# Start-up of the first FFN: slot use of the split modulation weights beside the early weight tiles

A Trainium2 kernel in Tile, reviewed for correctness before it was run.

## The reference

~~~python
import jax, jax.numpy as jnp
from jax import lax
import numpy as np
D_MODEL = 1024
BATCH = 1
SEQ = 512
DEPTH = 1
CTX_LEN = 256
GRID_W = 64
EPS = 1e-6
N_MOD = 9
D_FF = 2816
M_HEADS = 4
M_HD = 128
M_W = M_HEADS * M_HD
CONV_W = 3
CHUNK = 128
POOL_WINDOWS = (2, 4, 8, 16)
POOL_GROUPS = len(POOL_WINDOWS)
POOL_W = 512
POOL_GW = POOL_W // POOL_GROUPS
MIX_W = M_W + POOL_W
M_COLS = 3 * M_W + 4 * M_HEADS
IN_COLS = M_COLS + POOL_W
kernel_name = 'hybrid_mlstm_pool_macaron_dit'
def rmsnorm(x, g):
    xf = x.astype(jnp.float32)
    y = xf * lax.rsqrt(jnp.mean(xf * xf, axis=-1, keepdims=True) + EPS)
    return (y * g.astype(jnp.float32)).astype(x.dtype)
def ada_in(x, mod, j, g):
    return rmsnorm(x, g) * (1 + mod[:, 3 * j + 1, None]) + mod[:, 3 * j, None]
def ada_out(x, z, mod, j, g, res_w):
    return x + res_w * mod[:, 3 * j + 2, None] * rmsnorm(z, g)
def swiglu(y, w_in, w_out):
    a, b = jnp.split(y @ w_in, 2, axis=-1)
    return (jax.nn.silu(a) * b) @ w_out
def centred_mean(u, win, axis):
    n = u.shape[axis]
    lo, hi = win // 2, win - 1 - win // 2
    pad = [(0, 0)] * u.ndim
    pad[axis] = (lo + 1, hi)
    s = jnp.cumsum(jnp.pad(u.astype(jnp.float32), pad), axis=axis)
    tot = lax.slice_in_dim(s, win, win + n, axis=axis) - lax.slice_in_dim(s, 0, n, axis=axis)
    t = jnp.arange(n)
    cnt = (jnp.minimum(t + hi, n - 1) - jnp.maximum(t - lo, 0) + 1).astype(jnp.float32)
    shape = [1] * u.ndim
    shape[axis] = n
    return (tot / cnt.reshape(shape)).astype(u.dtype)
def pool_mixer(u, w_pool, pool_scale, on_grid):
    bsz, n, _ = u.shape
    outs = []
    for gi, win in enumerate(POOL_WINDOWS):
        ug = u[..., gi * POOL_GW:(gi + 1) * POOL_GW]
        if on_grid:
            rows = n // GRID_W
            ug2 = ug.reshape(bsz, rows, GRID_W, POOL_GW)
            pg = centred_mean(centred_mean(ug2, win, 2), win, 1).reshape(bsz, n, POOL_GW)
        else:
            pg = centred_mean(ug, win, 1)
        outs.append(pg - ug)
    d = jnp.stack(outs, axis=2)
    y = jnp.einsum('bngc,gcd->bngd', d, w_pool).reshape(bsz, n, POOL_W)
    return y * pool_scale
def short_conv(u, w, b):
    n = u.shape[1]
    h = CONV_W // 2
    up = jnp.pad(u, ((0, 0), (h, h), (0, 0)))
    out = b
    for j in range(CONV_W):
        out = out + up[:, j:j + n] * w[j]
    return out
def mlstm_inputs(p, conv_w, conv_b, w_q, w_k, i_bias, f_bias):
    bsz, n, _ = p.shape
    u = jax.nn.silu(short_conv(p[..., :M_W], conv_w, conv_b)).reshape(bsz, n, M_HEADS, M_HD)
    q = jnp.einsum('bnhd,hde->bhne', u, w_q).astype(jnp.float32)
    k = jnp.einsum('bnhd,hde->bhne', u, w_k).astype(jnp.float32)
    v = p[..., M_W:2 * M_W].reshape(bsz, n, M_HEADS, M_HD).transpose(0, 2, 1, 3).astype(jnp.float32)
    g0 = 3 * M_W
    ig = (p[..., g0:g0 + 2 * M_HEADS].reshape(bsz, n, 2, M_HEADS) + i_bias).astype(jnp.float32)
    fg = (p[..., g0 + 2 * M_HEADS:M_COLS].reshape(bsz, n, 2, M_HEADS) + f_bias).astype(jnp.float32)
    return q, k, v, ig.transpose(2, 0, 3, 1), fg.transpose(2, 0, 3, 1)
def mlstm_chunkwise(q, k, v, i_pre, f_pre):
    bsz, nh, t_len, dk = q.shape
    nc = t_len // CHUNK
    q = q.reshape(bsz, nh, nc, CHUNK, dk)
    k = k.reshape(bsz, nh, nc, CHUNK, dk) * (dk ** -0.5)
    v = v.reshape(bsz, nh, nc, CHUNK, dk)
    ip = i_pre.reshape(bsz, nh, nc, CHUNK)
    b = jnp.cumsum(jax.nn.log_sigmoid(f_pre).reshape(bsz, nh, nc, CHUNK), axis=-1)
    g = b[..., -1]
    a = g[..., None] - b + ip
    m_loc = jnp.max(a, axis=-1)
    wk = jnp.exp(a - m_loc[..., None])[..., None] * k
    ckv = jnp.einsum('bhclk,bhclv->bhckv', wk, v)
    cn = jnp.sum(wk, axis=3)
    def step(carry, inp):
        c_st, n_st, m_st = carry
        g_c, m_c, ckv_c, cn_c = inp
        m_new = jnp.maximum(g_c + m_st, m_c)
        a_old = jnp.exp(g_c + m_st - m_new)
        a_new = jnp.exp(m_c - m_new)
        c_new = a_old[..., None, None] * c_st + a_new[..., None, None] * ckv_c
        n_new = a_old[..., None] * n_st + a_new[..., None] * cn_c
        return (c_new, n_new, m_new), (c_st, n_st, m_st)
    init = (jnp.zeros((bsz, nh, dk, dk), jnp.float32), jnp.zeros((bsz, nh, dk), jnp.float32),
            jnp.zeros((bsz, nh), jnp.float32))
    xs = (jnp.moveaxis(g, -1, 0), jnp.moveaxis(m_loc, -1, 0), jnp.moveaxis(ckv, 2, 0), jnp.moveaxis(cn, 2, 0))
    _, (c_in, n_in, m_in) = lax.scan(step, init, xs)
    c_in = jnp.moveaxis(c_in, 0, 2)
    n_in = jnp.moveaxis(n_in, 0, 2)
    m_in = jnp.moveaxis(m_in, 0, -1)
    mask = jnp.tril(jnp.ones((CHUNK, CHUNK), dtype=bool))
    dmat = jnp.where(mask, b[..., :, None] - b[..., None, :] + ip[..., None, :], -jnp.inf)
    inter = b + m_in[..., None]
    m_t = jnp.maximum(jnp.max(dmat, axis=-1), inter)
    s = jnp.einsum('bhctk,bhcsk->bhcts', q, k) * jnp.exp(dmat - m_t[..., None])
    w_inter = jnp.exp(inter - m_t)
    num = w_inter[..., None] * jnp.einsum('bhctk,bhckv->bhctv', q, c_in) + jnp.einsum('bhcts,bhcsv->bhctv', s, v)
    den = w_inter * jnp.einsum('bhctk,bhck->bhct', q, n_in) + jnp.sum(s, axis=-1)
    h = num / jnp.maximum(jnp.abs(den), jnp.exp(-m_t))[..., None]
    return h.reshape(bsz, nh, t_len, dk)
def mlstm_bidir(p_lat, p_ctx, conv_w, conv_b, w_q, w_k, i_bias, f_bias):
    ql, kl, vl, il, fl = mlstm_inputs(p_lat, conv_w, conv_b, w_q, w_k, i_bias, f_bias)
    qc, kc, vc, ic, fc = mlstm_inputs(p_ctx, conv_w, conv_b, w_q, w_k, i_bias, f_bias)
    lc = qc.shape[2]
    cat = lambda a, b: jnp.concatenate([a, b], axis=2)
    rev = lambda a: jnp.flip(a, axis=2)
    h_f = mlstm_chunkwise(cat(qc, ql), cat(kc, kl), cat(vc, vl), cat(ic[0], il[0]), cat(fc[0], fl[0]))
    h_b = mlstm_chunkwise(cat(rev(qc), rev(ql)), cat(rev(kc), rev(kl)), cat(rev(vc), rev(vl)),
                          cat(rev(ic[1]), rev(il[1])), cat(rev(fc[1]), rev(fl[1])))
    h_lat = h_f[:, :, lc:] + rev(h_b[:, :, lc:])
    h_ctx = h_f[:, :, :lc] + rev(h_b[:, :, :lc])
    return h_lat, h_ctx
def mlstm_out(h, o, g):
    bsz, _, n, _ = h.shape
    h = h.transpose(0, 2, 1, 3)
    h = h * lax.rsqrt(jnp.mean(h * h, axis=-1, keepdims=True) + EPS) * g.reshape(M_HEADS, M_HD).astype(jnp.float32)
    return (h.reshape(bsz, n, M_W) * jax.nn.sigmoid(o.astype(jnp.float32))).astype(o.dtype)
def setup_inputs(seed: int = 0) -> dict:
    key = jax.random.key(seed)
    ks = jax.random.split(key, 24)
    nrm = lambda k, shape, s: jax.random.normal(k, shape, jnp.float32) * s
    f_base = jnp.linspace(3.0, 6.0, M_HEADS, dtype=jnp.float32)
    return {
        'x': nrm(ks[0], (BATCH, SEQ, D_MODEL), 1.0),
        'c': nrm(ks[1], (BATCH, D_MODEL), 1.0),
        'ctx': nrm(ks[2], (BATCH, CTX_LEN, D_MODEL), 1.0),
        'c_ctx': nrm(ks[3], (D_MODEL,), 1.0),
        'w_mod': nrm(ks[4], (DEPTH, D_MODEL, N_MOD * D_MODEL), D_MODEL ** -0.5),
        'b_mod': nrm(ks[5], (DEPTH, N_MOD * D_MODEL), 0.02),
        'norm_pre': 1.0 + nrm(ks[6], (DEPTH, 3, D_MODEL), 0.05),
        'norm_post': 1.0 + nrm(ks[7], (DEPTH, 3, D_MODEL), 0.05),
        'ffn_w_in': nrm(ks[8], (DEPTH, 2, D_MODEL, 2 * D_FF), D_MODEL ** -0.5),
        'ffn_w_out': nrm(ks[9], (DEPTH, 2, D_FF, D_MODEL), D_FF ** -0.5),
        'w_in': nrm(ks[10], (DEPTH, D_MODEL, IN_COLS), D_MODEL ** -0.5),
        'w_out': nrm(ks[11], (DEPTH, MIX_W, D_MODEL), MIX_W ** -0.5),
        'conv_w': nrm(ks[12], (DEPTH, CONV_W, M_W), CONV_W ** -0.5),
        'conv_b': nrm(ks[13], (DEPTH, M_W), 0.02),
        'w_q': nrm(ks[14], (DEPTH, M_HEADS, M_HD, M_HD), M_HD ** -0.5),
        'w_k': nrm(ks[15], (DEPTH, M_HEADS, M_HD, M_HD), M_HD ** -0.5),
        'i_bias': nrm(ks[16], (DEPTH, 2, M_HEADS), 0.1),
        'f_bias': f_base + nrm(ks[17], (DEPTH, 2, M_HEADS), 0.1),
        'head_norm': 1.0 + nrm(ks[18], (DEPTH, M_W), 0.05),
        'pool_w': nrm(ks[19], (DEPTH, POOL_GROUPS, POOL_GW, POOL_GW), POOL_GW ** -0.5),
        'pool_scale': 1.0 + nrm(ks[20], (DEPTH, POOL_W), 0.1),
    }
def reference(x, c, ctx, c_ctx, w_mod, b_mod, norm_pre, norm_post, ffn_w_in, ffn_w_out, w_in, w_out,
              conv_w, conv_b, w_q, w_k, i_bias, f_bias, head_norm, pool_w, pool_scale):
    sc = jax.nn.silu(c)
    scc = jax.nn.silu(c_ctx)[None]
    xc = ctx
    for l in range(DEPTH):
        ctx_out = l < DEPTH - 1
        mod = (sc @ w_mod[l] + b_mod[l]).reshape(-1, N_MOD, D_MODEL)
        modc = (scc @ w_mod[l] + b_mod[l]).reshape(1, N_MOD, D_MODEL)
        x = ada_out(x, swiglu(ada_in(x, mod, 0, norm_pre[l, 0]), ffn_w_in[l, 0], ffn_w_out[l, 0]),
                    mod, 0, norm_post[l, 0], 0.5)
        xc = ada_out(xc, swiglu(ada_in(xc, modc, 0, norm_pre[l, 0]), ffn_w_in[l, 0], ffn_w_out[l, 0]),
                     modc, 0, norm_post[l, 0], 0.5)
        p = ada_in(x, mod, 1, norm_pre[l, 1]) @ w_in[l]
        pc = ada_in(xc, modc, 1, norm_pre[l, 1]) @ (w_in[l] if ctx_out else w_in[l, :, :M_COLS])
        h_lat, h_ctx = mlstm_bidir(p[..., :M_COLS], pc[..., :M_COLS], conv_w[l], conv_b[l],
                                   w_q[l], w_k[l], i_bias[l], f_bias[l])
        mix = jnp.concatenate([mlstm_out(h_lat, p[..., 2 * M_W:3 * M_W], head_norm[l]),
                               pool_mixer(p[..., M_COLS:], pool_w[l], pool_scale[l], True)], axis=-1)
        x = ada_out(x, mix @ w_out[l], mod, 1, norm_post[l, 1], 1.0)
        if ctx_out:
            mixc = jnp.concatenate([mlstm_out(h_ctx, pc[..., 2 * M_W:3 * M_W], head_norm[l]),
                                    pool_mixer(pc[..., M_COLS:], pool_w[l], pool_scale[l], False)], axis=-1)
            xc = ada_out(xc, mixc @ w_out[l], modc, 1, norm_post[l, 1], 1.0)
        x = ada_out(x, swiglu(ada_in(x, mod, 2, norm_pre[l, 2]), ffn_w_in[l, 1], ffn_w_out[l, 1]),
                    mod, 2, norm_post[l, 2], 0.5)
        if ctx_out:
            xc = ada_out(xc, swiglu(ada_in(xc, modc, 2, norm_pre[l, 2]), ffn_w_in[l, 1], ffn_w_out[l, 1]),
                         modc, 2, norm_post[l, 2], 0.5)
    return x
_drawn_inputs = setup_inputs
def setup_inputs(seed=0):
    import zlib
    import numpy as np
    out = dict(_drawn_inputs(seed))
    spreads = {}
    factors = {'conv_b': 4.894, 'i_bias': 8.0, 'head_norm': 4.97}
    for name, (base, spread) in spreads.items():
        noise = np.random.default_rng([zlib.crc32(name.encode()), seed]).standard_normal(out[name].shape)
        drawn = base * np.exp(spread * noise) if base else spread * noise
        out[name] = __import__('jax').numpy.asarray(drawn.astype(out[name].dtype))
    for name, factor in factors.items():
        out[name] = (out[name] * factor).astype(out[name].dtype)
    return out
~~~

## The kernel before

This version deadlocked:

~~~text
DeadlockException: Deadlock detected!
Tile pa_751 (needed by I-753, InstMatmult from kernel.py::67) is waiting for a slot of tag 'a' of pool 'ps_a' (bufs=4); all of that tag's slots are held by pa_254, pa_255, pa_256, pa_257.
Tile winh_516 (needed by I-518, InstTensorCopy from kernel.py::63) is waiting for a slot of tag 'win' of pool 'wpool' (bufs=8); all of that tag's slots are held by winh_338, winh_344, winh_452, winh_458, winl_339, winl_345, winl_453, winl_459.
Tile raw_626 (needed by I-627, InstDMACopy from kernel.py::279) is waiting for a slot of tag 'raw' (without tag= or offset=, a tile's tag is its name) of pool 'rpool' (bufs=4); all of that tag's slots are held by raw_514, raw_528, raw_543, raw_557.
If the tiles on a line above must be live at the same time, raise bufs= for their tag or give some of them another tag.
  line 784, in kernel: with _tile.TileContext(nc) as tc:
~~~

~~~python
from contextlib import ExitStack
import concourse.bass as bass
import concourse.tile as tile
from concourse import mybir
from concourse._compat import with_exitstack
from concourse.masks import make_identity
F32 = mybir.dt.float32
F32R = mybir.dt.float32r
BF16 = mybir.dt.bfloat16
AF = mybir.ActivationFunctionType
ALU = mybir.AluOpType
PSUM = bass.MemoryType.PSUM
DRAM = bass.MemoryType.DRAM
P = 128
D = 1024
KD = D // P
DFF = 2816
NF = DFF // P
NCTX = 256
NLAT = 512
NT = NCTX + NLAT
NTT = NT // P
NH = 4
M_W = 512
GCOL = 3 * M_W
PCOL = GCOL + 16
EPS = 1e-6
WINDOWS = (2, 4, 8, 16)
GROWS, GW = 8, 64
HB = 16
@with_exitstack
def tile_layer(ctx: ExitStack, tc: tile.TileContext, x, c, ctxt, c_ctx, w_mod, b_mod, norm_pre, norm_post,
               ffn_w_in, ffn_w_out, w_in, w_out, conv_w, conv_b, w_q, w_k, i_bias, f_bias, head_norm, pool_w,
               pool_scale, pool_inv, out, dbg=None):
    nc = tc.nc
    V, S, G, T = nc.vector, nc.scalar, nc.gpsimd, nc.tensor
    load = nc.sync.dma_start
    dbg = dbg or {}
    const = ctx.enter_context(tc.tile_pool(name="const", bufs=1))
    ypool = ctx.enter_context(tc.tile_pool(name="ypool", bufs=1))
    wpool = ctx.enter_context(tc.tile_pool(name="wpool", bufs=8))
    rpool = ctx.enter_context(tc.tile_pool(name="rpool", bufs=4))
    spool = ctx.enter_context(tc.tile_pool(name="spool", bufs=8))
    dpool = ctx.enter_context(tc.tile_pool(name="dpool", bufs=1, space=DRAM))
    ps_a = ctx.enter_context(tc.tile_pool(name="ps_a", bufs=4, space=PSUM))
    ps_z = ctx.enter_context(tc.tile_pool(name="ps_z", bufs=2, space=PSUM))
    ps_t = ctx.enter_context(tc.tile_pool(name="ps_t", bufs=2, space=PSUM))
    def pa():
        return ps_a.tile([P, 512], F32, tag="a", name="pa")
    def pz():
        return ps_z.tile([P, 512], F32, tag="z", name="pz")
    def pt():
        return ps_t.tile([P, 512], F32, tag="t", name="pt")
    def raw():
        return rpool.tile([P, D], F32, tag="raw", name="raw")
    def small(n=8):
        return spool.tile([P, 8], F32, tag="sm", name="sm")[:, 0:n]
    def sub_to(eng, out_ap, a, b):
        eng.tensor_tensor(out=out_ap, in0=a, in1=b, op=ALU.subtract)
    def split_w(src, pool=wpool, tag="win", lo_eng=V):
        hi = pool.tile([P, D], F32R, tag=tag, name=tag + "h")
        lo = pool.tile([P, D], F32R, tag=tag, name=tag + "l")
        S.copy(hi, src)
        sub_to(lo_eng, lo, src, hi.bitcast(F32))
        return hi, lo
    def mm3(out_ap, wh, wl, xh, xl, first, last):
        T.matmul(out_ap, lhsT=wh, rhs=xh, start=first, stop=False)
        T.matmul(out_ap, lhsT=wl, rhs=xh, start=False, stop=False)
        T.matmul(out_ap, lhsT=wh, rhs=xl, start=False, stop=last)
    def load_cols(w_ap, c0):
        r = raw()
        load(r.rearrange("p (k c) -> p k c", c=P), w_ap[:, c0:c0 + P].rearrange("(k p) c -> p k c", p=P))
        return r
    def kc(t, n=P):
        return t.rearrange("p (k c) -> p k c", c=n)
    ident = const.tile([P, P], F32, name="ident")
    make_identity(nc, ident)
    ones_r = const.tile([P, P], F32R, name="ones_r")
    ones = const.tile([P, P], F32, name="ones")
    V.memset(ones, 1.0)
    V.tensor_copy(ones_r, ones)
    mhalf = const.tile([P, 8], F32, name="mhalf")
    V.memset(mhalf, -0.5)
    sel4 = const.tile([4, 2], F32, name="sel4")
    V.tensor_add(sel4, ident[0:4, 0:2], ident[0:4, 2:4])
    prow = const.tile([64, P], F32, name="prow")
    load(prow[0:8], c)
    load(prow[8:16], c_ctx)
    load(prow[16:32], b_mod[0:2].rearrange("j (k p) -> (j k) p", p=P))
    load(prow[32:40], norm_pre[0:1].rearrange("j (k p) -> (j k) p", p=P))
    load(prow[40:52], conv_w)
    load(prow[52:56], conv_b)
    load(prow[56:60], head_norm)
    load(prow[60:64], pool_scale)
    ppc = pt()
    T.transpose(out=ppc[:, 0:64], in_=prow, identity=ident[0:64, 0:64])
    pcol = const.tile([P, 64], F32, name="pcol")
    V.tensor_copy(pcol, ppc[:, 0:64])
    sc = const.tile([P, 16], F32, name="sc")
    S.activation(out=sc, in_=pcol[:, 0:16], func=AF.Silu)
    sc4 = const.tile([P, KD, 4], F32R, name="sc4")
    sc_ks = sc.rearrange("p (s k) -> p k s", k=KD)
    V.tensor_copy(sc4[:, :, 0:2], sc_ks)
    V.tensor_sub(sc4[:, :, 2:4], sc_ks, sc4[:, :, 0:2].bitcast(F32))
    def power(ms, n):
        r = small(n)
        G.tensor_tensor(out=r, in0=ms, in1=mhalf[:, 0:n], op=ALU.pow)
        return r
    def square_to(ssq, src, junk):
        S.activation(out=junk, in_=src, func=AF.Square, scale=D ** -0.5, accum_out=ssq)
    def rstd1(src, junk):
        ms = small(1)
        square_to(ms, src, junk)
        m2 = small(1)
        G.tensor_scalar(out=m2, in0=ms, scalar1=EPS, scalar2=None, op0=ALU.add)
        return power(m2, 1)
    def rstd2(halves):
        m2 = small(1)
        G.tensor_scalar(out=m2, in0=halves[:, 0:1], scalar1=halves[:, 1:2], scalar2=EPS, op0=ALU.add, op1=ALU.add)
        return power(m2, 1)
    yh = ypool.tile([P, KD, NT], F32R, name="yh")
    yl = ypool.tile([P, KD, NT], F32R, name="yl")
    rows = {}
    x1_d = [dpool.tile([P, D], F32, name=f"x1_{t}") for t in range(4)]
    x2_d = [dpool.tile([P, D], F32, name=f"x2_{t}") for t in range(4)]
    def ada_tile(t, z, halves, xr, gc, store, nxt, junk):
        r = rstd2(halves)
        if nxt is None:
            for h in range(2):
                cs = slice(h * 512, (h + 1) * 512)
                V.scalar_tensor_tensor(out=z[:, cs], in0=z[:, cs], scalar=r, in1=gc[:, cs], op0=ALU.mult, op1=ALU.mult)
                V.tensor_add(z[:, cs], z[:, cs], xr[:, cs])
                load(store[:, cs], z[:, cs])
            return
        V.scalar_tensor_tensor(out=z, in0=z, scalar=r, in1=gc, op0=ALU.mult, op1=ALU.mult)
        V.tensor_add(z, z, xr)
        if store is not None:
            load(store, z)
        r2 = rstd1(z, junk)
        V.tensor_scalar_mul(xr, z, r2)
        scale, shift = nxt
        ts = slice(t * P, (t + 1) * P)
        yf = z if store is None else raw()
        for q in range(2):
            p = pt()
            for j in range(4):
                k = 4 * q + j
                T.transpose(out=p[:, j * P:(j + 1) * P], in_=xr[:, k * P:(k + 1) * P], identity=ident)
            for j in range(4):
                k = 4 * q + j
                S.activation(out=yf[:, k * P:(k + 1) * P], in_=p[:, j * P:(j + 1) * P], func=AF.Identity,
                             scale=scale[:, k:k + 1], bias=shift[:, k:k + 1])
            ks = slice(4 * q, 4 * q + 4)
            ysrc = kc(yf[:, q * 512:(q + 1) * 512])
            S.copy(yh[:, ks, ts], ysrc)
            V.tensor_sub(yl[:, ks, ts], ysrc, yh[:, ks, ts].bitcast(F32))
    def bc_row(tl, key):
        load(tl, rows[key].broadcast_to([P, D]))
        return tl
    def columns(name, keys):
        n = len(keys)
        crow = spool.tile([32, P], F32, tag="crow", name="crow", bufs=1)
        for i, key in enumerate(keys):
            load(crow[8 * i:8 * i + 8, :], rows[key].rearrange("o (k p) -> (o k) p", p=P))
        p = pt()
        T.transpose(out=p[:, 0:8 * n], in_=crow[0:8 * n, :], identity=ident[0:8 * n, 0:8 * n])
        ccol = const.tile([P, 32], F32, tag=name, name=name)
        V.tensor_copy(ccol[:, 0:8 * n], p[:, 0:8 * n])
        return [ccol[:, 8 * i:8 * i + 8] for i in range(n)]
    class Ffn:
        def __init__(self, wi, wo_ap, tiles, c_lo, c_hi, pool, done, filler, junk):
            self.wi, self.wo_ap, self.tiles, self.c_lo, self.pool = wi, wo_ap, tiles, c_lo, pool
            self.done, self.filler, self.junk = done, filler, junk
            self.ncol = c_hi - c_lo
            self.g, self.w = {}, {}
        def weights(self, f):
            ah, al = split_w(load_cols(self.wi, f * P))
            bh, bl = split_w(load_cols(self.wi, DFF + f * P))
            self.w[f] = ((kc(ah), kc(al)), (kc(bh), kc(bl)))
            self.g[f] = tuple(self.pool.tile([P, self.ncol], F32R, tag=n, name=n, bufs=4) for n in ("gh", "gl"))
        def accumulate(self, f, c0, n, qs, ks):
            for k in ks:
                for q, (wh, wl) in zip(qs, self.w[f]):
                    mm3(q[:, 0:n], wh[:, k], wl[:, k], yh[:, k, c0:c0 + n], yl[:, k, c0:c0 + n], k == 0, k == KD - 1)
        def gate(self, f, c0, n, qs):
            qa, qb = qs
            gh, gl = self.g[f]
            s = self.pool.tile([P, 512], F32, tag="s", name="s", bufs=2)
            S.activation(out=s[:, 0:n], in_=qa[:, 0:n], func=AF.Silu)
            V.tensor_mul(s[:, 0:n], s[:, 0:n], qb[:, 0:n])
            o = c0 - self.c_lo
            S.copy(gh[:, o:o + n], s[:, 0:n])
            V.tensor_sub(gl[:, o:o + n], s[:, 0:n], gh[:, o:o + n].bitcast(F32))
        def block(self, f, c0, n):
            qs = (pa(), pa())
            for i in range(2):
                wh, wl = self.w[f][i]
                for k in range(KD):
                    mm3(qs[i][:, 0:n], wh[:, k], wl[:, k], yh[:, k, c0:c0 + n], yl[:, k, c0:c0 + n],
                        k == 0, k == KD - 1)
            self.gate(f, c0, n, qs)
        def in_f(self, f, blocks):
            self.weights(f)
            for c0, n in blocks:
                self.block(f, c0, n)
            self.filler()
        def out_g(self, fs, first, last):
            ws = []
            for f in fs:
                r = raw()
                load(r, self.wo_ap[f * P:(f + 1) * P, :])
                ws.append(split_w(r, pool=self.pool, tag="wo"))
            z = self.z
            for i, t in enumerate(self.tiles):
                halves = small(2)
                for h in range(2):
                    q = pz()
                    cols = slice(h * 512, (h + 1) * 512)
                    for j, f in enumerate(fs):
                        gh, gl = self.g[f]
                        wh, wl = ws[j]
                        ts = slice(t * P - self.c_lo, (t + 1) * P - self.c_lo)
                        mm3(q, gh[:, ts], gl[:, ts], wh[:, cols], wl[:, cols], j == 0, j == len(fs) - 1)
                    if first:
                        V.tensor_copy(z[:, i, cols], q)
                    else:
                        V.tensor_add(z[:, i, cols], z[:, i, cols], q)
                    if last:
                        square_to(halves[:, h:h + 1], z[:, i, cols], self.junk[:, cols])
                if last:
                    self.done(t, z[:, i, :], halves)
        def run(self, blocks_of, started=()):
            groups = [list(range(2 * i, min(NF, 2 * i + 2))) for i in range((NF + 1) // 2)]
            for i, gr in enumerate(groups):
                for f in gr:
                    if f not in started:
                        self.in_f(f, blocks_of(f))
                if i == 0:
                    self.z = self.pool.tile([P, len(self.tiles), D], F32, tag="z", name="z", bufs=1)
                else:
                    self.out_g(groups[i - 1], i == 1, False)
            self.out_g(groups[-1], False, True)
    with ExitStack() as sx:
        pool = sx.enter_context(tc.tile_pool(name="ffn1", bufs=6))
        def m4(dt=F32):
            return pool.tile([P, D], dt, tag="m4", name="m4")
        junk = pool.tile([P, D], BF16, name="junk", bufs=1)
        chain = {}
        def done1(t, z, halves):
            if not chain:
                begin_chain()
            st = 1 if t < 2 else 0
            xr = raw()
            load(xr, ctxt[t * P:(t + 1) * P, :] if t < 2 else x[(t - 2) * P:(t - 1) * P, :])
            ada_tile(t, z, halves, xr, chain["g"][st], None if t < 2 else x1_d[t - 2], chain["y"][st], junk)
        blocks1 = ((0, 384), (384, 384))
        f1 = Ffn(ffn_w_in[0], ffn_w_out[0], range(NTT), 0, NT, pool, done1, lambda: filler(), junk)
        xnT = pool.tile([P, KD, NT], F32, tag="z", name="xnT", bufs=1)
        for t in range(NTT):
            xt = m4()
            load(xt, ctxt[t * P:(t + 1) * P, :] if t < 2 else x[(t - 2) * P:(t - 1) * P, :])
            r = rstd1(xt, junk)
            V.tensor_scalar_mul(xt, xt, r)
            for q in range(2):
                p = pt()
                for j in range(4):
                    k = 4 * q + j
                    T.transpose(out=p[:, j * P:(j + 1) * P], in_=xt[:, k * P:(k + 1) * P], identity=ident)
                S.copy(xnT[:, 4 * q:4 * q + 4, t * P:(t + 1) * P], kc(p))
        ab = const.tile([P, 2, KD, 2], F32, name="ab")
        early = [(0, blocks1[0], (pa(), pa())), (0, blocks1[1], (pa(), pa())), (1, blocks1[0], (pz(), pz()))]
        for q in range(4):
            pr = pt()
            rowt = spool.tile([4, 512], F32, tag="rowt", name="rowt", bufs=2)
            for ty in range(2):
                for kh in range(2):
                    r = raw()
                    cs = ty * D + q * 256
                    load(kc(r, 256), w_mod[kh * 512:(kh + 1) * 512, cs:cs + 256].rearrange("(k p) c -> p k c", p=P))
                    wh, wl = split_w(r)
                    for j in range(4):
                        k = kh * 4 + j
                        o = pr[0:4, ty * 256:(ty + 1) * 256]
                        T.matmul(o, lhsT=sc4[:, k], rhs=kc(wh, 256)[:, j], start=(k == 0), stop=False)
                        T.matmul(o, lhsT=sc4[:, k], rhs=kc(wl, 256)[:, j], start=False, stop=(k == KD - 1))
                S.copy(rowt[:, ty * 256:(ty + 1) * 256], pr[0:4, ty * 256:(ty + 1) * 256])
            pc = pt()
            for j in range(4):
                T.matmul(pc[:, 2 * j:2 * j + 2], lhsT=rowt[:, j * P:(j + 1) * P], rhs=sel4, start=True, stop=True)
            pcv = pc[:, 0:8].rearrange("p (t k s) -> p t k s", t=2, k=2)
            ks = slice(2 * q, 2 * q + 2)
            bview = pcol[:, 16:32].rearrange("p (t k) -> p t k", t=2)
            for ty in range(2):
                V.tensor_tensor(out=ab[:, ty, ks, :], in0=pcv[:, ty],
                                in1=bview[:, ty, ks].rearrange("p (k o) -> p k o", o=1).broadcast_to([P, 2, 2]),
                                op=ALU.add)
            V.scalar_tensor_tensor(out=ab[:, 1, ks, :], in0=ab[:, 1, ks, :], scalar=1.0,
                                   in1=pcol[:, 32 + 2 * q:34 + 2 * q].rearrange("p (k o) -> p k o", o=1).broadcast_to([P, 2, 2]),
                                   op0=ALU.add, op1=ALU.mult)
            for k in range(2 * q, 2 * q + 2):
                for st, c0, n in ((1, 0, NCTX), (0, NCTX, NLAT)):
                    v = xnT[:, k, c0:c0 + n]
                    V.tensor_scalar(out=v, in0=v, scalar1=ab[:, 1, k, st:st + 1], scalar2=ab[:, 0, k, st:st + 1],
                                    op0=ALU.mult, op1=ALU.add)
                S.copy(yh[:, k], xnT[:, k])
                sub_to(V, yl[:, k], xnT[:, k], yh[:, k].bitcast(F32))
            if q < 2:
                f1.weights(q)
            for f, (c0, n), qs in early:
                if q >= f:
                    f1.accumulate(f, c0, n, qs, range(0, 2 * q + 2) if q == f else range(2 * q, 2 * q + 2))
        for f, (c0, n), qs in early:
            f1.gate(f, c0, n, qs)
        f1.block(1, *blocks1[1])
        def mod_steps():
            for blk, streams in ((2, (0, 1)), (3, (0, 1)), (4, (0, 1)), (5, (0,)), (6, (0,)), (7, (0,)), (8, (0,))):
                accs = {}
                for st in streams:
                    accs[st] = m4()
                    G.memset(accs[st], 0.0)
                    load(accs[st][0:1, :], b_mod[blk:blk + 1, :])
                for k in range(KD):
                    w = m4()
                    load(w, w_mod[k * P:(k + 1) * P, blk * D:(blk + 1) * D])
                    for st in streams:
                        V.scalar_tensor_tensor(out=accs[st], in0=w, scalar=sc[:, st * KD + k:st * KD + k + 1],
                                               in1=accs[st], op0=ALU.mult, op1=ALU.add)
                    yield
                j, ty = divmod(blk, 3)
                for st in streams:
                    ah, al = split_w(accs[st])
                    res = m4()
                    if ty:
                        gb = m4()
                        src = norm_pre if ty == 1 else norm_post
                        load(gb, src[j:j + 1, :].broadcast_to([P, D]))
                    for h in range(2):
                        cols = slice(h * 512, (h + 1) * 512)
                        p = pt()
                        T.matmul(p, lhsT=ones_r, rhs=ah[:, cols], start=True, stop=False)
                        T.matmul(p, lhsT=ones_r, rhs=al[:, cols], start=False, stop=True)
                        if ty == 0:
                            S.copy(res[:, cols], p)
                        elif ty == 1:
                            V.scalar_tensor_tensor(out=res[:, cols], in0=p, scalar=1.0, in1=gb[:, cols],
                                                   op0=ALU.add, op1=ALU.mult)
                        else:
                            V.scalar_tensor_tensor(out=res[:, cols], in0=p, scalar=(1.0 if j == 1 else 0.5),
                                                   in1=gb[:, cols], op0=ALU.mult, op1=ALU.mult)
                    row = dpool.tile([1, D], F32, name=f"row{blk}_{st}")
                    rows[(blk, st)] = row
                    load(row, res[0:1, :])
                    yield
        steps = mod_steps()
        def filler():
            for _ in range(4):
                next(steps, None)
        def begin_chain():
            for _ in steps:
                pass
            chain["g"] = [bc_row(m4(), (2, st)) for st in range(2)]
            cols = columns("ycol1", [(4, 0), (3, 0), (4, 1), (3, 1)])
            chain["y"] = [(cols[0], cols[1]), (cols[2], cols[3])]
        f1.run(lambda f: blocks1, started=(0, 1))
    if "y1" in dbg:
        load(dbg["y1"], yh.bitcast(F32))
    with ExitStack() as sx:
        pool = sx.enter_context(tc.tile_pool(name="mix", bufs=1))
        def h4(dt=F32):
            return pool.tile([P, D], dt, tag="h4", name="h4", bufs=HB)
        vx = pool.tile([P, NTT, NH, P + 1], F32, name="vx")
        V.memset(vx[:, :, :, P:P + 1], 1.0)
        wv = []
        for q in range(4):
            r = raw()
            load(kc(r, 512), w_in[q * 256:(q + 1) * 256, M_W:2 * M_W].rearrange("(k p) c -> p k c", p=P))
            wh, wl = split_w(r)
            wv += [(kc(wh, 512)[:, j], kc(wl, 512)[:, j]) for j in range(2)]
        for t in range(NTT):
            q = pa()
            ts = slice(t * P, (t + 1) * P)
            for k in range(KD):
                mm3(q, yh[:, k, ts], yl[:, k, ts], wv[k][0], wv[k][1], k == 0, k == KD - 1)
            S.copy(vx[:, t, :, 0:P], kc(q))
        rg = raw()
        rgv = kc(rg)
        G.memset(rg, 0.0)
        gb = const.tile([P, 1], F32, name="gb")
        V.memset(gb, 0.0)
        for j in range(4):
            cs = GCOL + 4 * j
            load(rgv[:, :, 32 * j:32 * j + 4], w_in[:, cs:cs + 4].rearrange("(k p) c -> p k c", p=P))
            src = i_bias if j < 2 else f_bias
            load(gb[32 * j:32 * j + 4, :], src[j % 2:j % 2 + 1, :].rearrange("d h -> h d"))
        wh, wl = split_w(rg)
        wh, wl = kc(wh), kc(wl)
        R = 64
        ir, fr, tr, rst, br, dr, mu = (h4() for _ in range(7))
        for c0, n in ((0, 384), (384, 384)):
            q = pa()
            for k in range(KD):
                mm3(q[:, 0:n], wh[:, k], wl[:, k], yh[:, k, c0:c0 + n], yl[:, k, c0:c0 + n], k == 0, k == KD - 1)
            S.activation(out=ir[:, c0:c0 + n], in_=q[:, 0:n], func=AF.Identity, bias=gb, scale=1.0)
        V.tensor_copy(fr[0:R, 0:NT], ir[R:2 * R, 0:NT])
        i_ = ir[0:R, 0:NT]
        f_ = fr[0:R, 0:NT]
        t_ = tr[0:R, 0:NT]
        V.scalar_tensor_tensor(out=t_, in0=f_, scalar=-1.0, in1=f_, op0=ALU.mult, op1=ALU.max)
        S.activation(out=t_, in_=t_, func=AF.Exp, scale=-1.0)
        S.activation(out=t_, in_=t_, func=AF.Ln, bias=ones[0:R, 0:1], scale=1.0)
        V.scalar_tensor_tensor(out=f_, in0=f_, scalar=0.0, in1=t_, op0=ALU.min, op1=ALU.subtract)
        def ch(tl, p0=0, p1=R):
            return tl[p0:p1, 0:NT].rearrange("p (c t) -> p c t", t=P)
        V.memset(rst[0:R, 0:NT], 1.0)
        V.memset(ch(rst, 0, 32)[:, :, 0:1], 0.0)
        V.memset(ch(rst, 32, R)[:, :, P - 1:P], 0.0)
        V.memset(dr[0:R, 0:NT], 0.0)
        lo, hi = slice(0, 32), slice(32, R)
        V.tensor_tensor_scan(out=br[lo, 0:NT], data0=rst[lo, 0:NT], data1=fr[lo, 0:NT], initial=0.0,
                             op0=ALU.mult, op1=ALU.add)
        V.tensor_tensor_scan(out=br[hi, 0:NT][:, ::-1], data0=rst[hi, 0:NT][:, ::-1], data1=fr[hi, 0:NT][:, ::-1],
                             initial=0.0, op0=ALU.mult, op1=ALU.add)
        V.tensor_sub(i_, i_, br[0:R, 0:NT])
        V.tensor_copy(ch(dr, 0, 32)[:, 1:6, 0:1], ch(br, 0, 32)[:, 0:5, P - 1:P])
        V.tensor_copy(ch(dr, 32, R)[:, 0:1, P - 1:P], ch(br, 32, R)[:, 1:2, 0:1])
        V.tensor_copy(ch(dr, 32, R)[:, 2:5, P - 1:P], ch(br, 32, R)[:, 3:6, 0:1])
        V.tensor_copy(ch(dr, 32, R)[:, 5:6, P - 1:P], ch(br, 32, R)[:, 0:1, 0:1])
        V.tensor_tensor_scan(out=mu[lo, 0:NT], data0=dr[lo, 0:NT], data1=ir[lo, 0:NT], initial=0.0,
                             op0=ALU.add, op1=ALU.max)
        V.tensor_tensor_scan(out=mu[hi, 0:NCTX][:, ::-1], data0=dr[hi, 0:NCTX][:, ::-1], data1=ir[hi, 0:NCTX][:, ::-1],
                             initial=0.0, op0=ALU.add, op1=ALU.max)
        V.tensor_tensor_scan(out=mu[hi, NCTX:NT][:, ::-1], data0=dr[hi, NCTX:NT][:, ::-1],
                             data1=ir[hi, NCTX:NT][:, ::-1], initial=mu[hi, 0:1], op0=ALU.add, op1=ALU.max)
        mc = const.tile([R, 18], F32, name="mc")
        V.memset(mc, 0.0)
        mcv = mc.rearrange("p (a b) -> p a b", b=1)
        V.tensor_add(mcv[lo, 1:6], ch(dr, 0, 32)[:, 1:6, 0:1], ch(mu, 0, 32)[:, 0:5, P - 1:P])
        V.tensor_add(mcv[hi, 0:1], ch(dr, 32, R)[:, 0:1, P - 1:P], ch(mu, 32, R)[:, 1:2, 0:1])
        V.tensor_add(mcv[hi, 2:5], ch(dr, 32, R)[:, 2:5, P - 1:P], ch(mu, 32, R)[:, 3:6, 0:1])
        V.tensor_add(mcv[hi, 5:6], ch(dr, 32, R)[:, 5:6, P - 1:P], ch(mu, 32, R)[:, 0:1, 0:1])
        V.tensor_copy(mcv[lo, 12:18], ch(mu, 0, 32)[:, :, P - 1:P])
        V.tensor_copy(mcv[hi, 12:18], ch(mu, 32, R)[:, :, 0:1])
        V.tensor_sub(mc[:, 6:12], mc[:, 0:6], mc[:, 12:18])
        S.activation(out=mc[:, 6:12], in_=mc[:, 6:12], func=AF.Exp)
        V.tensor_sub(ch(tr), ch(ir), mcv[:, 12:18].broadcast_to([R, 6, P]))
        S.activation(out=t_, in_=t_, func=AF.Exp)
        V.tensor_copy(tr[R:2 * R, 0:NT], i_)
        LA = slice(NCTX, NT)
        V.tensor_add(br[0:R, LA], br[0:R, LA], mu[0:R, LA])
        S.activation(out=br[0:R, LA], in_=br[0:R, LA], func=AF.Exp, scale=-1.0)
        negmu = pool.tile([R, 2, NLAT], F32R, name="negmu")
        V.tensor_scalar_mul(mu[0:R, LA], mu[0:R, LA], -1.0)
        S.copy(negmu[:, 0], mu[0:R, LA])
        V.tensor_sub(negmu[:, 1], mu[0:R, LA], negmu[:, 0].bitcast(F32))
        tcol = pool.tile([P, 6, 2, 2, 4], F32, name="tcol")
        for half in range(2):
            p = pt()
            for j in range(3):
                T.transpose(out=p[:, j * P:(j + 1) * P], in_=tr[:, (3 * half + j) * P:(3 * half + j + 1) * P],
                            identity=ident)
            for a in range(2):
                V.tensor_copy(tcol[:, 3 * half:3 * half + 3, a],
                              p[:, 0:384].rearrange("p (c a d r) -> p c a d r", c=3, a=2, d=2)[:, :, a, :, 0:4])
        gcol = pool.tile([P, 4, 2, 4], F32, name="gcol")
        p = pt()
        for j in range(4):
            T.transpose(out=p[:, j * R:(j + 1) * R], in_=br[0:R, NCTX + j * P:NCTX + (j + 1) * P],
                        identity=ident[0:R, 0:R])
        V.tensor_copy(gcol, p[:, 0:4 * R].rearrange("p (c d r) -> p c d r", c=4, d=2)[:, :, :, 0:4])
        selm = ident[0:R, 0:R].rearrange("p (d r) -> p d r", d=2)[:, :, 0:4]
        sel = pool.tile([R, 8], F32R, name="sel")
        bd = pool.tile([R, 8, 12], F32, name="bd")
        for d in range(2):
            V.tensor_copy(sel[:, 4 * d:4 * d + 4], selm[:, d])
            V.tensor_tensor(out=bd[:, 4 * d:4 * d + 4],
                            in0=selm[:, d].rearrange("p (r o) -> p r o", o=1).broadcast_to([R, 4, 12]),
                            in1=mc[:, 0:12].rearrange("p (o a) -> p o a", o=1).broadcast_to([R, 4, 12]), op=ALU.mult)
        p = pt()
        T.matmul(p[:, 0:96], lhsT=ones[0:R, :], rhs=bd.rearrange("p a b -> p (a b)"), start=True, stop=True)
        cs_b = pool.tile([P, 8, 12], F32, name="cs_b")
        V.tensor_copy(cs_b.rearrange("p a b -> p (a b)"), p[:, 0:96])
        masks = pool.tile([P, 2, P], F32, name="masks")
        G.memset(masks, 1.0)
        G.affine_select(out=masks[:, 0], in_=masks[:, 0], pattern=[[1, P]], compare_op=ALU.is_ge, fill=0.0, base=0,
                        channel_multiplier=-1)
        G.affine_select(out=masks[:, 1], in_=masks[:, 1], pattern=[[-1, P]], compare_op=ALU.is_ge, fill=0.0, base=0,
                        channel_multiplier=1)
        wqk = pool.tile([P, 2, NH, P], F32, name="wqk")
        load(wqk[:, 0], w_q.rearrange("h d e -> d h e"))
        load(wqk[:, 1], w_k.rearrange("h d e -> d h e"))
        wp = pool.tile([P, NH, P], F32, name="wp")
        load(wp, pool_w.rearrange("g d e -> d g e"))
        mix = {}
        def to_mix(k, src):
            m = h4(F32R)
            S.copy(m[:, 0:512], src)
            V.tensor_sub(m[:, 512:1024], src, m[:, 0:512].bitcast(F32))
            mix[k] = m
        def project(q, wts, c0, n):
            wh, wl = wts
            for k in range(KD):
                mm3(q[:, 0:n], wh[:, k], wl[:, k], yh[:, k, c0:c0 + n], yl[:, k, c0:c0 + n], k == 0, k == KD - 1)
        def cols(c0):
            wh, wl = split_w(load_cols(w_in, c0))
            return kc(wh), kc(wl)
        PW = GW + 16
        def pool_front(g):
            win = WINDOWS[g]
            wts = cols(PCOL + g * P)
            q = pa()
            project(q, wts, NCTX, NLAT)
            A = h4()[:, 0:GROWS * PW].rearrange("p (r c) -> p r c", c=PW)
            G.memset(A, 0.0)
            S.copy(A[:, :, 8:8 + GW], kc(q, GW))
            idh = h4()
            inv, dh = kc(idh[:, 0:512], GW), kc(idh[:, 512:1024], GW)
            load(idh[:, 0:512], pool_inv[g:g + 1, :].broadcast_to([P, NLAT]))
            def padd(o, a, b):
                G.tensor_tensor(out=o, in0=a, in1=b, op=ALU.add)
            src = A
            lv = 2
            while lv <= win:
                l, r = (1, 0) if lv == 2 else (lv // 4, lv // 4)
                if lv == win:
                    m = 0
                    o = h4().rearrange("p (r c) -> p r c", c=GW)
                    G.memset(o[:, 0:4], 0.0)
                    G.memset(o[:, 12:16], 0.0)
                    dst = o[:, 4:12, :]
                else:
                    m = (win - lv) // 2
                    o = h4()[:, 0:GROWS * PW].rearrange("p (r c) -> p r c", c=PW)
                    dst = o[:, :, 8 - m:8 + GW + m]
                padd(dst, src[:, :, 8 - m - l:8 + GW + m - l], src[:, :, 8 - m + r:8 + GW + m + r])
                src = o
                lv *= 2
            if win <= GROWS:
                lv = 2
                while lv <= win:
                    l, r = (1, 0) if lv == 2 else (lv // 4, lv // 4)
                    m = (win - lv) // 2
                    o = h4().rearrange("p (r c) -> p r c", c=GW)
                    padd(o[:, 4 - m:12 + m], src[:, 4 - m - l:12 + m - l], src[:, 4 - m + r:12 + m + r])
                    src = o
                    lv *= 2
                tot = src[:, 4:12]
            else:
                o = h4().rearrange("p (r c) -> p r c", c=GW)
                padd(o[:, 0:4], src[:, 4:8], src[:, 8:12])
                padd(o[:, 4:6], o[:, 0:2], o[:, 2:4])
                padd(o[:, 6:7], o[:, 4:5], o[:, 5:6])
                tot = o[:, 6:7, :].broadcast_to([P, GROWS, GW])
            G.tensor_tensor(out=inv, in0=tot, in1=inv, op=ALU.mult)
            G.tensor_tensor(out=dh, in0=inv, in1=A[:, :, 8:8 + GW], op=ALU.subtract)
            return idh
        def pool_back(g, idh):
            q = pz()
            T.matmul(q, lhsT=wp[:, g], rhs=idh[:, 512:1024], start=True, stop=True)
            mf = idh[:, 0:512]
            S.activation(out=mf, in_=q, func=AF.Identity, scale=pcol[:, 60 + g:61 + g])
            to_mix(NH + g, mf)
        DKS = float(P) ** -0.5
        def head_front(h):
            wts = cols(h * P)
            up = h4()
            for c0, c1 in ((0, 1), (257, 259), (771, 772)):
                V.memset(up[:, c0:c1], 0.0)
            for c0, n, o in ((0, NCTX, 1), (NCTX, NLAT, 259)):
                q = pa()
                project(q, wts, c0, n)
                S.copy(up[:, o:o + n], q[:, 0:n])
            ua = h4()
            u0 = ua[:, 0:770]
            S.activation(out=u0, in_=up[:, 0:770], func=AF.Identity, scale=pcol[:, 40 + h:41 + h],
                         bias=pcol[:, 52 + h:53 + h])
            for j in (1, 2):
                V.scalar_tensor_tensor(out=u0, in0=up[:, j:j + 770], scalar=pcol[:, 40 + 4 * j + h:41 + 4 * j + h],
                                       in1=u0, op0=ALU.mult, op1=ALU.add)
            S.activation(out=u0, in_=u0, func=AF.Silu)
            uc = [ua[:, t * P:(t + 1) * P] for t in range(2)] + [ua[:, 258 + t * P:258 + (t + 1) * P] for t in range(4)]
            ul = ua[:, 258:770]
            qk = h4()
            qT, kT = qk[:, 0:512], qk[:, 512:1024]
            q = pa()
            T.matmul(q, lhsT=wqk[:, 0, h], rhs=ul, start=True, stop=True)
            S.copy(qT, q)
            q = pa()
            T.matmul(q, lhsT=wqk[:, 1, h], rhs=ul, start=True, stop=True)
            S.mul(kT, q, DKS)
            kn = pool.tile([P, 6, P], F32, tag="kn", name="kn", bufs=2)
            for half in range(2):
                q = pa()
                for j in range(3):
                    T.matmul(q[:, j * P:(j + 1) * P], lhsT=uc[3 * half + j], rhs=wqk[:, 1, h], start=True, stop=True)
                S.mul(kn[:, 3 * half:3 * half + 3], kc(q[:, 0:384]), DKS)
            sm = h4()
            q = pa()
            for j in range(4):
                T.matmul(q[:, j * P:(j + 1) * P], lhsT=kT[:, j * P:(j + 1) * P], rhs=qT[:, j * P:(j + 1) * P],
                         start=True, stop=True)
            for d in range(2):
                V.tensor_tensor(out=kc(sm[:, d * 512:(d + 1) * 512]), in0=kc(q),
                                in1=masks[:, d].rearrange("p (o t) -> p o t", o=1).broadcast_to([P, 4, P]),
                                op=ALU.mult)
            return qT, kn, sm
        def out_gate(h):
            wts = cols(2 * M_W + h * P)
            q = pa()
            project(q, wts, NCTX, NLAT)
            og = pool.tile([P, 512], F32, tag="og", name="og", bufs=2)
            S.activation(out=og, in_=q, func=AF.Tanh, scale=0.5)
            V.tensor_scalar(out=og, in0=og, scalar1=0.5, scalar2=0.5, op0=ALU.mult, op1=ALU.add)
            return og
        def core(h, fr_):
            qT, kn, sm = fr_
            hm = h4()
            hs = hm[:, 0:512]
            for d in range(2):
                dh = 4 * d + h
                sd = sm[:, d * 512:(d + 1) * 512]
                order = (0, 1, 2, 3, 4, 5) if d == 0 else (1, 0, 5, 4, 3, 2)
                wk = h4()[:, 0:6 * P]
                V.tensor_tensor(out=kc(wk), in0=kn, in1=tcol[:, :, 0, d, h:h + 1].broadcast_to([P, 6, P]), op=ALU.mult)
                kv = [pt(), pt()]
                for ci in range(5):
                    o = kv[ci // 3][:, (ci % 3) * (P + 1):(ci % 3 + 1) * (P + 1)]
                    T.matmul(o, lhsT=kc(wk)[:, order[ci]], rhs=vx[:, order[ci], h], start=True, stop=True)
                st = pool.tile([P, 5, P + 1], F32, tag="st", name="st", bufs=2)
                S.copy(st[:, 0], kv[0][:, 0:P + 1])
                for ci in range(1, 5):
                    o = kv[ci // 3][:, (ci % 3) * (P + 1):(ci % 3 + 1) * (P + 1)]
                    V.scalar_tensor_tensor(out=st[:, ci], in0=st[:, ci - 1],
                                           scalar=cs_b[:, dh, 6 + order[ci]:7 + order[ci]], in1=o,
                                           op0=ALU.mult, op1=ALU.add)
                q = pz()
                T.matmul(q, lhsT=sel[:, dh:dh + 1].broadcast_to([R, P]), rhs=negmu[:, 0], start=True, stop=False)
                T.matmul(q, lhsT=sel[:, dh:dh + 1].broadcast_to([R, P]), rhs=negmu[:, 1], start=False, stop=True)
                eq = h4()
                ex, qw = eq[:, 0:512], eq[:, 512:1024]
                for j in range(4):
                    cs = slice(j * P, (j + 1) * P)
                    V.tensor_scalar(out=ex[:, cs], in0=q[:, cs], scalar1=tcol[:, 2 + j, 1, d, h:h + 1], scalar2=0.0,
                                    op0=ALU.add, op1=ALU.min)
                    S.activation(out=qw[:, cs], in_=q[:, cs], func=AF.Exp, bias=cs_b[:, dh, 2 + j:3 + j], scale=1.0)
                S.activation(out=ex, in_=ex, func=AF.Exp)
                V.tensor_mul(sd, sd, ex)
                V.tensor_mul(qw, qw, qT)
                dn = small(4)
                for js, nn in ((range(0, 3), 3), (range(3, 4), 1)):
                    q = pt()
                    j0 = js[0]
                    for i, jj in enumerate(js):
                        j = jj if d == 0 else 3 - jj
                        cs = slice(j * P, (j + 1) * P)
                        o = q[:, i * (P + 1):(i + 1) * (P + 1)]
                        T.matmul(o, lhsT=sd[:, cs], rhs=vx[:, 2 + j, h], start=True, stop=False)
                        T.matmul(o, lhsT=qw[:, cs], rhs=st[:, 1 + jj], start=False, stop=True)
                    den = q[:, 0:nn * (P + 1)].rearrange("p (c e) -> p c e", e=P + 1)[:, :, P:P + 1]
                    gs = gcol[:, j0:j0 + nn, d, h:h + 1] if d == 0 else gcol[:, ::-1][:, j0:j0 + nn, d, h:h + 1]
                    dv = dn[:, j0:j0 + nn].rearrange("p (c e) -> p c e", e=1)
                    V.scalar_tensor_tensor(out=dv, in0=den, scalar=-1.0, in1=gs, op0=ALU.mult, op1=ALU.max)
                    V.tensor_tensor(out=dv, in0=dv, in1=den, op=ALU.max)
                    V.reciprocal(dv, dv)
                    for i, jj in enumerate(js):
                        j = jj if d == 0 else 3 - jj
                        cs = slice(j * P, (j + 1) * P)
                        o = q[:, i * (P + 1):i * (P + 1) + P]
                        if d == 0:
                            S.mul(hs[:, cs], o, dn[:, jj:jj + 1])
                        else:
                            V.scalar_tensor_tensor(out=hs[:, cs], in0=o, scalar=dn[:, jj:jj + 1], in1=hs[:, cs],
                                                   op0=ALU.mult, op1=ALU.add)
            return hm
        def head_back(h, hm, og):
            hs, mf = hm[:, 0:512], hm[:, 512:1024]
            ssq = small(4)
            for j in range(4):
                cs = slice(j * P, (j + 1) * P)
                S.activation(out=mf[:, cs], in_=hs[:, cs], func=AF.Square, accum_out=ssq[:, j:j + 1])
            ms = small(4)
            G.tensor_scalar(out=ms, in0=ssq, scalar1=1.0 / P, scalar2=EPS, op0=ALU.mult, op1=ALU.add)
            r = power(ms, 4)
            V.tensor_tensor(out=kc(hs), in0=kc(hs), in1=r.rearrange("p (c e) -> p c e", e=1).broadcast_to([P, 4, P]),
                            op=ALU.mult)
            q = pz()
            for j in range(4):
                cs = slice(j * P, (j + 1) * P)
                T.transpose(out=q[:, cs], in_=hs[:, cs], identity=ident)
            V.scalar_tensor_tensor(out=mf, in0=q, scalar=pcol[:, 56 + h:57 + h], in1=og, op0=ALU.mult, op1=ALU.mult)
            to_mix(h, mf)
        order_g = (3, 2, 1, 0)
        fr_q = [head_front(0)]
        pd = {order_g[0]: pool_front(order_g[0])}
        for h in range(NH):
            if h + 1 < NH:
                fr_q.append(head_front(h + 1))
            hm = core(h, fr_q.pop(0))
            og = out_gate(h)
            if h + 1 < NH:
                pd[order_g[h + 1]] = pool_front(order_g[h + 1])
            head_back(h, hm, og)
            pool_back(order_g[h], pd.pop(order_g[h]))
        junk = pool.tile([P, D], BF16, tag="kn", name="junk2", bufs=2)
        zt = [h4() for _ in range(4)]
        gc = bc_row(h4(), (5, 0))
        ycol2 = columns("ycol2", [(7, 0), (6, 0)])
        halves = [small(2) for _ in range(4)]
        korder = (7, 6, 0, 5, 1, 4, 2, 3)
        for half in range(2):
            cols = slice(half * 512, (half + 1) * 512)
            ws = {}
            for a in range(0, 8, 2):
                r = raw()
                for j in range(2):
                    k = korder[a + j]
                    load(r[:, j * 512:(j + 1) * 512], w_out[k * P:(k + 1) * P, cols])
                wh, wl = split_w(r)
                for j in range(2):
                    ws[korder[a + j]] = (kc(wh, 512)[:, j], kc(wl, 512)[:, j])
            def zmm(q, t, k):
                m = mix[k]
                mm3(q, m[:, t * P:(t + 1) * P], m[:, 512 + t * P:512 + (t + 1) * P], ws[k][0], ws[k][1],
                    k == korder[0], k == korder[-1])
            if half == 0:
                qs = [pa() for _ in range(4)]
                for k in korder:
                    for t in range(4):
                        zmm(qs[t], t, k)
                for t in range(4):
                    V.tensor_copy(zt[t][:, cols], qs[t])
                    square_to(halves[t][:, 0:1], zt[t][:, cols], junk[:, cols])
            else:
                for t in range(4):
                    q = pa()
                    for k in korder:
                        zmm(q, t, k)
                    V.tensor_copy(zt[t][:, cols], q)
                    square_to(halves[t][:, 1:2], zt[t][:, cols], junk[:, cols])
                    xr = raw()
                    load(xr, x1_d[t])
                    ada_tile(t + 2, zt[t], halves[t], xr, gc, x2_d[t], ycol2, junk)
    with ExitStack() as sx:
        pool = sx.enter_context(tc.tile_pool(name="ffn2", bufs=6))
        junk = pool.tile([P, D], BF16, name="junk3", bufs=1)
        gc2 = pool.tile([P, D], F32, name="gc2", bufs=1)
        bc_row(gc2, (8, 0))
        def done2(t, z, halves):
            xr = raw()
            load(xr, x2_d[t - 2])
            ada_tile(t, z, halves, xr, gc2, out[(t - 2) * P:(t - 1) * P, :], None, junk)
        f2 = Ffn(ffn_w_in[1], ffn_w_out[1], range(2, NTT), NCTX, NT, pool, done2, lambda: None, junk)
        f2.run(lambda f: ((NCTX, 256), (NCTX + 256, 256)) if f < 2 else ((NCTX, NLAT),))
_INS = ['x', 'c', 'ctx', 'c_ctx', 'w_mod', 'b_mod', 'norm_pre', 'norm_post', 'ffn_w_in', 'ffn_w_out', 'w_in', 'w_out',
        'conv_w', 'conv_b', 'w_q', 'w_k', 'i_bias', 'f_bias', 'head_norm', 'pool_w', 'pool_scale']
_SHAPES = {
    'x': (NLAT, D), 'c': (KD, P), 'ctx': (NCTX, D), 'c_ctx': (KD, P), 'w_mod': (D, 9 * D), 'b_mod': (9, D),
    'norm_pre': (3, D), 'norm_post': (3, D), 'ffn_w_in': (2, D, 2 * DFF), 'ffn_w_out': (2, DFF, D),
    'w_in': (D, PCOL + 512), 'w_out': (D, D), 'conv_w': (12, P), 'conv_b': (4, P), 'w_q': (4, P, P),
    'w_k': (4, P, P), 'i_bias': (2, 4), 'f_bias': (2, 4), 'head_norm': (4, P), 'pool_w': (4, P, P),
    'pool_scale': (4, P),
}
def pool_inverse():
    import numpy as np
    def counts(n, win):
        lo, hi = win // 2, win - 1 - win // 2
        t = np.arange(n)
        return np.minimum(t + hi, n - 1) - np.maximum(t - lo, 0) + 1
    return np.stack([1.0 / np.outer(counts(GROWS, w), counts(GW, w)).reshape(-1) for w in WINDOWS]).astype(np.float32)
def kernel(**inputs):
    import numpy as _np
    import concourse.bacc as _bacc
    import concourse.tile as _tile
    from concourse import mybir as _mybir
    from concourse.bass_utils import run_bass_kernel_spmd as _run
    nc = _bacc.Bacc("TRN2", target_bir_lowering=False, num_devices=1)
    arrays, args = {}, []
    def give(name, a):
        arrays[f"in_{name}_dram"] = a
        args.append(nc.dram_tensor(f"in_{name}_dram", a.shape, _mybir.dt.from_np(a.dtype), kind="ExternalInput").ap())
    for name in _INS:
        give(name, _np.ascontiguousarray(inputs[name]).reshape(_SHAPES[name]))
    give("pool_inv", pool_inverse())
    args.append(nc.dram_tensor("out_0_dram", (1, NLAT, D), F32, kind="ExternalOutput").ap())
    with _tile.TileContext(nc) as tc:
        tile_layer(tc, *args[:-1], args[-1][0])
    r = _run(nc, [arrays], core_ids=[0])
    return r.results[0]["out_0_dram"]
~~~

## The change

The start of the kernel computes the first shift and scale columns from `w_mod` in four column groups, and runs the first FFN's early accumulations as each pair of feature chunks becomes ready. The high and low halves of each `w_mod` piece now go to the `wo` tag of the FFN pool, which is idle until the first output projection. The eight `win` slots are left for the two FFN weight sets that stay live across all four groups. The arithmetic and the order of the code stay the same.

~~~diff
--- before.py
+++ after.py
@@ -276,9 +276,9 @@
                 for kh in range(2):
                     r = raw()
                     cs = ty * D + q * 256
                     load(kc(r, 256), w_mod[kh * 512:(kh + 1) * 512, cs:cs + 256].rearrange("(k p) c -> p k c", p=P))
-                    wh, wl = split_w(r)
+                    wh, wl = split_w(r, pool=pool, tag="wo")
                     for j in range(4):
                         k = kh * 4 + j
                         o = pr[0:4, ty * 256:(ty + 1) * 256]
                         T.matmul(o, lhsT=sc4[:, k], rhs=kc(wh, 256)[:, j], start=(k == 0), stop=False)
~~~

## The check

The check is the build for the chip, then a run in the instruction-level simulator with its race detector on. The run must end, and the outputs must be finite and agree with the reference within bounds. The ways it can end:

A. it passes
B. a data race: two accesses to the same memory (SBUF, PSUM or DRAM) that nothing orders, a PSUM bank conflict among them
C. a semaphore race: a wait that different increments can meet, or an increment or clear that is not ordered with a wait and can change what the wait sees
D. deadlock or hang: instructions wait on each other for ever, whether the build finds the cycle, the simulator stops, or the run times out
E. NaN or inf turns up in an output or on the way
F. wrong values: finite, but they differ from the reference by more than the check allows
G. a read of memory that was never written or still holds another tile's data, or an access out of bounds
H. the build refuses the kernel: no space, an operand or instruction that the hardware rules do not allow, or a check of the builder such as low-precision accumulation
I. the chip stops the program with an error

## The review, before the run

**Slots, the first risk.** Tiles of one tag take slots in code order of first write. A walk in program order can therefore always proceed if no first write brings the live tiles of its tag above `bufs`. Most tags were counted that way.

- `win` (8): `f1.weights(0)` takes 4 at q=0, and they live until q=3. `f1.weights(1)` takes 4 at q=1, and they live until `f1.block(1, *blocks1[1])`. That makes 8, and the old q=2 `split_w(r)` asked for a ninth, which is the reported cycle. With the change nothing else takes `win` in that span. Later, `weights(f)` holds 4 and a `mod_steps` split holds 2. `wv` holds exactly 8 and `ws` exactly 8 per half, each with no other `win` tile live.
- `wo` (6, from `name="ffn1", bufs=6`): each `w_mod` piece holds 2 until its eight matmuls are done. `out_g` holds 4 and first writes after q=3.
- `raw` (4): one live in the loop, two in `ada_tile` (`xr`, `yf`).
- `a` (4): the early blocks hold 4 until `gate`; no other `pa()` is written before that. `w_out` half 0 holds 4.
- `z` in PSUM (2): the f=1 early block holds both until `gate`, and the next user is `out_g`.
- `t` (2): `pr` then `pc`, at most 2; `kv` in `core` holds 2, released before the next `q = pt()`.
- SBUF tag `z` (1): `xnT` is last read at q=3; the accumulator is first written in `out_g(groups[0])`.
- `gh`/`gl` (4): chunks 0 to 3 are live, then `out_g` frees 0 and 1 before chunk 4.
- `m4` (6): at most 3 live in `mod_steps`, 2 for `chain["g"]`. All 66 generator steps fit in the 20 fillers of 4.
- `sm` (8): four `halves` plus a short chain at worst. `h4` (16): about 13 at the peak, eight `mix` tiles plus four `zt` and `gc` at the end. `kn` (2): two heads.

**Space.** `wo` already had six 4 KiB slots for `out_g`, so no pool grows. The outer pools come to about 104 KiB, `ffn1` adds 102 KiB and `mix` adds about 103.5 KiB. All stay below the roughly 208 KiB that the Trainium skill's "SBUF — State Buffer" page leaves usable, with under 1 KiB spare in `mix`.

**Scope and names.** At the changed line `pool` is the `ffn1` pool. The later rebindings to `mix` and `ffn2` come after every use through `m4`. `split_w` makes `[P, D]` F32R tiles either way, so `kc(wh, 256)[:, j]` is the same view.

**PSUM groups.** `pr` holds two groups in one bank, columns 0–255 and 256–511. The Trainium skill's "PSUM — Partial Sum Buffer" page says a starting matmul clears the written bits of the whole bank but not its data. The `ty` loop finishes group 0 before group 1 starts, so nothing is lost. Each early accumulator has its own bank: 4 + 2 + 2 = 8 banks in all. `accumulate` gives f=0 chunks 0–1, 2–3, 4–5, 6–7, and gives f=1 chunks 0–3 at q=1 and then pairs. Start falls at k=0 and stop at k=7 once each.

**Ordering.** A reused `wo` slot is written only after the matmuls that read it. Tile generates these waits from the tile accesses, and no manual semaphore exists. `yh` is rewritten in `ada_tile` only after its tracked readers.

**Numerics.** `sc4` carries high and low rows, `sel4` adds row 0 to row 2 and row 1 to row 3, and both `wh` and `wl` are multiplied, so the product is complete. `cs = ty * D + q * 256` picks shift then scale, matching `ab[:, 0]` and `ab[:, 1]`. Early gates plus `block(1, ...)` fill both column blocks of chunks 0 and 1 before `started=(0, 1)` skips them.

**Reads of unwritten data.** The partly written `h4` tiles are read only where written: `up` covers columns 0–771 and `tr` all 128 partitions. `halves` in a non-final `out_g` is neither written nor read.

**Least trusted place.** The `win` tag is full at exactly 8 of 8 from q=1 until q=3, then again for `wv` and `ws`. The count closes with no spare. What remains is that no result shown for this code reaches past scheduling.

Chances: A 76%, B 2%, C 1%, D 7%, E 2%, F 6%, G 2%, H 3%, I 1%.

Forecast: A.

## The result

The version passed the check.

## Why

**What the earlier run decides.** The change answers one reported cycle. In code order the holders come first. `f1.weights(q)` runs at q=0 and q=1, and each call makes two `split_w` pairs, so four pairs or eight `win` tiles stay live. That matches the four pairs in the message: winh_338, winh_344, winh_452, winh_458 and their `winl` partners.

The waiter, winh_516, comes after them. `weights(1)` is the last code at q=1 that writes `win`, so the next first write of that tag is the first `w_mod` piece at q=2.

Set 0 is last read by `accumulate` at q=3. Set 1 is last read by `f1.block(1, *blocks1[1])` after the loop. Both need `yh` chunks 4 to 7, whose scale and shift come from `pr` at q=2 and q=3. `pr` at q=2 needs winh_516, so the cycle closed.

The other two lines follow from it. The four held `raw` tiles are the four pieces of q=2. raw_626 is the next one, the first of q=3; line 279 is that load by the hunk header. pa_751 is the `pa()` of `f1.block`, after the four early banks.

**Why the new version holds.** `wh, wl = split_w(r, pool=pool, tag="wo")` removes the ninth request. The `wo` tag has six slots from `name="ffn1", bufs=6`. A piece keeps two until its eight matmuls are done, and none of them reads an FFN weight. Pieces therefore retire in code order. `out_g`, the tag's other user, is first called after the loop and holds four at a time.

**No new space.** `out_g` already required those `wo` slots, with tiles of the same `[P, D]` shape and type. Two more `wpool` slots would cost 8 KiB per partition. By count that takes `ffn1` from about 206 to 214 KiB and `mix` from about 207.5 to 215.5, past the roughly 208 KiB of the Trainium skill's "SBUF — State Buffer" page. That alternative was not run.

**Values.** The views `kc(wh, 256)[:, j]` and `kc(wl, 256)[:, j]` are unchanged, so the product with `sc4` is the same as before. Tile orders each reuse of a `wo` slot after the matmuls that read it. The two column ranges of `pr` are finished one after the other, so the second start flag harms no open sum.

**Slips near these counts (by reasoning, not run).**
- `if q < 2` turned into `q < 3`: a third weight set needs slots 9 to 12 of `win` while eight are held. No `pr` needs that set, so by count it waits until set 0 is freed at q=3 and does not by itself close the cycle, but its two `raw` tiles stay held meanwhile.
- A fourth entry in `early`, for the second block of f=1: all eight PSUM banks are spoken for (4 + 2 + 2). With `pa()` tiles it would wait for the `gate` of an earlier entry, as `f1.block` does now. With two `pt()` tiles it would close a cycle, because `pr` at q=2 would wait for banks freed by a `gate` that needs `pr`.
- `wo` with one slot: a deadlock, because the write of `lo` reads `hi` and so needs a second slot.

**What is not settled.** The pass gives no slack for any tag and no error margin. Since the earlier version stopped while being scheduled, this pass is the only evidence for the later stages, and it covers them as a whole. No run isolates the numerics of the mixer or of the second FFN.

## On a chip

The pass leaves open how closely a chip matches the simulator in the rounding of the F32R splits and in GpSimd `pow`, on which nothing is shown. It also leaves open the ScalarE functions: the Trainium skill's "ScalarE: Activation LUTs" page measures `exp` off by up to 165 ULP on trn2, and nothing shown says whether the simulator uses the same tables. Speed was not shown either.

## The review in hindsight

The forecast was right. The step that decided it was the live count of `win`: four from `f1.weights(0)`, four from `f1.weights(1)`, "and the old q=2 `split_w(r)` asked for a ninth". It was joined to the check that `wo` has six slots and no other user before the loop ends.

The review then listed counts for most other tags in code order instead of stopping at the reported one. That mattered because the message listed three tags, and freeing one could have exposed a second shortage. It did not say outright that the `a` and `raw` lines were consequences of the `win` line, but its counts for both tags close.

The review left 7% on a deadlock although its own counts left no place for one; it named the exactly full `win` tag as its least trusted place. The space sums, with under 1 KiB to spare in `mix`, agree with a build that was accepted.

## What to carry to other kernels

When a tile allocator reports several tags in one deadlock, put waiters and holders in code order and find the one whose release depends on the waiter; the other lines may only be stuck behind it. Moving short-lived tiles off a tag that long-lived tiles fill can break the cycle without new memory, if the borrowed tag has enough slots and its own users come later. After such a move, recount every tag over the same span, because a tag that is exactly full leaves no room for one more live tile.
